# A change to a kernel

A Trainium2 kernel in raw Bass. Each change is traced through the code before it is run; then its result is given, and at the end why.

## The inputs

From the reference program:

~~~python
D_MODEL = 1024
BATCH = 1
SEQ = 256
DEPTH = 2
CHUNK = 64
N_MIXERS = 2
DA_HEADS = 8
DA_HEAD_DIM = 64
DA_V_DIM = 2 * DA_HEAD_DIM
DA_PROJ = 3 * DA_HEADS * 2 * DA_HEAD_DIM
Q_BLOCK = 128
GLA_HEADS = 4
GLA_KEY_WIDTH = D_MODEL // 2
GLA_VAL_WIDTH = D_MODEL
GLA_DK = GLA_KEY_WIDTH // GLA_HEADS
GLA_DV = GLA_VAL_WIDTH // GLA_HEADS
GLA_PROJ = 2 * GLA_KEY_WIDTH + 2 * GLA_VAL_WIDTH
GLA_GATE_RANK = 16
GLA_TAU = 16.0
FFN_DIM = 2816
N_EXPERTS = 8
TOP_K = 2
EXPERT_DIM = 3584
EXPERT_BLOCK = 256
NORM_EPS = 1e-6
kernel_name = "hybrid_diffattn_gla_moe_adaln_encoder"
_drawn_inputs = setup_inputs
def setup_inputs(seed: int = 0) -> dict:
    key = jax.random.key(seed)
    ks = iter(jax.random.split(key, 40))
    n_a = (DEPTH + 1) // 2
    n_b = DEPTH // 2
    D = D_MODEL
    def nrm(shape, scale):
        return jax.random.normal(next(ks), shape, jnp.float32) * scale
    def gain(shape):
        return 1.0 + nrm(shape, 0.05)
    return {
        "x": nrm((BATCH, SEQ, D), 1.0),
        "c": nrm((BATCH, D), 1.0),
        "ada_w": nrm((DEPTH, D, 6 * D), D ** -0.5),
        "ada_b": nrm((DEPTH, 6 * D), 0.02),
        "norm1_g": gain((DEPTH, D)),
        "norm2_g": gain((DEPTH, D)),
        "da_w_in": nrm((n_a, D, DA_PROJ), D ** -0.5),
        "da_q_gain": gain((n_a, 2, DA_HEAD_DIM)),
        "da_k_gain": gain((n_a, 2, DA_HEAD_DIM)),
        "da_lam_q1": nrm((n_a, DA_HEAD_DIM), 0.1),
        "da_lam_k1": nrm((n_a, DA_HEAD_DIM), 0.1),
        "da_lam_q2": nrm((n_a, DA_HEAD_DIM), 0.1),
        "da_lam_k2": nrm((n_a, DA_HEAD_DIM), 0.1),
        "da_subln_g": gain((n_a, DA_V_DIM)),
        "da_w_out": nrm((n_a, DA_HEADS * DA_V_DIM, D), (DA_HEADS * DA_V_DIM) ** -0.5),
        "gla_w_in": nrm((n_b, D, GLA_PROJ), D ** -0.5),
        "gla_w_a1": nrm((n_b, D, GLA_GATE_RANK), D ** -0.5),
        "gla_w_a2": nrm((n_b, GLA_GATE_RANK, GLA_KEY_WIDTH), GLA_GATE_RANK ** -0.5),
        "gla_b_a": nrm((n_b, GLA_KEY_WIDTH), 0.1),
        "gla_out_g": gain((n_b, GLA_DV)),
        "gla_w_out": nrm((n_b, GLA_VAL_WIDTH, D), GLA_VAL_WIDTH ** -0.5),
        "ffn_w1": nrm((n_a, D, FFN_DIM), D ** -0.5),
        "ffn_w3": nrm((n_a, D, FFN_DIM), D ** -0.5),
        "ffn_w2": nrm((n_a, FFN_DIM, D), FFN_DIM ** -0.5),
        "moe_router": nrm((n_b, D, N_EXPERTS), D ** -0.5),
        "moe_w1": nrm((n_b, N_EXPERTS, D, EXPERT_DIM), D ** -0.5),
        "moe_w3": nrm((n_b, N_EXPERTS, D, EXPERT_DIM), D ** -0.5),
        "moe_w2": nrm((n_b, N_EXPERTS, EXPERT_DIM, D), EXPERT_DIM ** -0.5),
    }
def setup_inputs(seed=0):
    import zlib
    import numpy as np
    out = dict(_drawn_inputs(seed))
    spreads = {}
    factors = {'da_k_gain': 3.006, 'da_lam_q1': 6.995, 'da_lam_k1': 8.0}
    for name, (base, spread) in spreads.items():
        noise = np.random.default_rng([zlib.crc32(name.encode()), seed]).standard_normal(out[name].shape)
        drawn = base * np.exp(spread * noise) if base else spread * noise
        out[name] = __import__('jax').numpy.asarray(drawn.astype(out[name].dtype))
    for name, factor in factors.items():
        out[name] = (out[name] * factor).astype(out[name].dtype)
    return out
~~~

## The kernel

This version passes the check below. Parts that the changes do not touch are left out, as marked.

~~~python
import math
from contextlib import ExitStack
import concourse.bass as bass
from concourse import mybir
ALU = mybir.AluOpType
ACT = mybir.ActivationFunctionType
AX_X = mybir.AxisListType.X
F32 = mybir.dt.float32
F32R = mybir.dt.float32r
I32 = mybir.dt.int32
P = 128
D = 1024
S = 256
TT = S // P
KT = D // P
# ... lines 16 to 29 left out
FW = 512
FPC = FW // P
ECW = [1024, 1024, 1024, 512]
# ... lines 33 to 36 left out
SLOTS = 6
SLOT = KT * FW
SUB = 1024
PPC = SLOT // SUB
PIECES = 5
OVER = 4
AHEAD = PIECES - 1
BASE = "ABABCBAB"
KINDS = BASE + "A" * OVER
PLACES = (NE - 1, 3, 1, 4, 0, 5, 2, 6)
HALF = 64
XT = 32
CAPS = {"A": P, "B": HALF, "C": P + XT}
SPREAD_BANKS = {"A": (2, 3, 4, 5), "B": (1, 3, 5, 7), "C": (2, 3, 5, 2)}
def stream_before_experts():
    ada = iter([("ada0", i) for i in range(4, 12)] + [("ada1", i) for i in range(12)])
    order = [("ada0", 2), ("ada0", 0), ("in0", 0), ("in0", 2), ("ada0", 3), ("ada0", 1)]
# ... lines 54 to 68 left out
def stream_of_expert(kind):
    order = []
# ... lines 71 to 78 left out
def build(nc, t):
    order = stream_before_experts()
    index = {key: i for i, key in enumerate(order)}
    PRE = len(order)
    orders = {kind: stream_of_expert(kind) for kind in CAPS}
    PER = len(orders["A"])
# ... lines 85 to 103 left out
    PT_AT = {"A": g_last["w3", 0] + 5, "C": g_last["w3", 1] + 4}
    XPT_AT = PT_AT["C"] + 4
    GAIN_AT = g_last["w3", 1] + 5
# ... lines 107 to 109 left out
    GATHER_AT = g_last["w3", ECH - 1] + 5
    LOW_AT = GATHER_AT + 3
    MORE_IN = 3
    LEFTS = {"A": 0, "B": 2 * PER, "C": 2 * PER // 3}
    GROUPS = [(0,), (1, 2), (3, 4), (5, 6), (7,)] + [(NE + o,) for o in range(OVER)]
    group_in = {group[0] - 1: g for g, group in enumerate(GROUPS) if 0 < group[0] < NE}
    SPLITS = [m for m in range(NE + OVER) if KINDS[m] != "B"]
# ... lines 117 to 124 stand in the diff
    ada_order = [k for k in order if k[0].startswith("ada") and k not in by_columns]
    ada_rank = {k: i + 1 for i, k in enumerate(ada_order)}
    ROOT = {"norm0": 0, "qk": 1, "sub": 9, "norm1": 13, "norm2": 14, "gla": 15, "norm3": 19}
    with ExitStack() as ctx:
        def sb(name, shape, dt=F32):
            return ctx.enter_context(nc.sbuf_tensor(name, shape, dt))
        def sem(name):
            return ctx.enter_context(nc.semaphore(name))
        with ExitStack() as of_mixers:
            def sb_mixer(name, shape):
                return of_mixers.enter_context(nc.sbuf_tensor(name, shape, F32))
            V = sb_mixer("V", [P, TT, D])
# ... lines 137 to 139 left out
            hT = sb_mixer("hT", [P, KT, S])
            halves = sb_mixer("halves", [P, P])
            dist = sb_mixer("dist", [P, S])
# ... lines 143 to 150 stand in the diff
        ident = sb("ident", [P, P])
        ones = sb("ones", [P, P])
        slot_no = sb("slot_no", [P, P])
        NPAR = 8 + 16 + 16 + 96 + 5
        C0, N1, N2, AB, QG = 0, 8, 24, 40, 136
        c_act = sb("c_act", [P, KT])
        lam = sb("lam", [P, 4])
        fold = sb("fold", [P, NE])
        mod = sb("mod", [P, 2, 48])
        ada_acc = sb("ada_acc", [P, 2, 1024])
        cols = sb("cols", [P, 4, KT])
        eps = sb("eps", [P, 4])
        gq = sb("gq", [P, 8])
        rstd = sb("rstd", [P, KT, S])
        with ExitStack() as of_work:
            work = of_work.enter_context(nc.sbuf_tensor("work", [P, 2, 2048], F32))
# ... lines 167 to 187 left out
        h_hi = sb("h_hi", [P, TT, D], F32R)
        Pm = sb("Pm", [P, TT, 2 * P], F32R)
# ... lines 190 to 194 left out
        psum = [ctx.enter_context(nc.psum_tensor(f"bank{i}", [P, 512], F32)) for i in range(8)]
        s_small = sem("s_small")
        s_xin = sem("s_xin")
        s_lamin = sem("s_lamin")
        s_late = sem("s_late")
        s_blank = sem("s_blank")
# ... lines 201 to 206 stand in the diff
        s_constv = sem("s_constv")
        s_tp = sem("s_tp")
        s_par = sem("s_par")
# ... lines 210 to 270 left out
        g_hi = sem("g_hi")
        g_lo = sem("g_lo")
        g_free = sem("g_free")
# ... lines 274 to 325 left out
        s_xt2 = sem("s_xt2")
        s_xa = sem("s_xa")
# ... lines 328 to 334 stand in the diff
        s_sct_end = sem("s_sct_end")
        s_add_end = sem("s_add_end")
# ... lines 337 to 378 left out
        before, lower_e = work[:, 1, 0:P], work[:, 1, P:P + NE * NE].rearrange("p (e o) -> p e o", e=NE)
# ... lines 380 to 382 left out
        hidx = work[:, 1, 512:1024].rearrange("p (b j n) -> p b j n", b=2, j=4)
        xb = work[:, 1, 1024:1536].rearrange("p (k n) -> p k n", k=KT)
# ... lines 385 to 390 stand in the diff
        o_lo = w_hi[:, 1:3, :].rearrange("p b (k s) -> p (b k) s", s=S)
        cmp_a = ada_acc[:, 0, 0:128].rearrange("p (t e o) -> p t e o", t=TT, e=NE)
# ... lines 393 to 425 left out
        def slot_view(i, k, n):
            return ring[:, i % SLOTS, 0:k * n].rearrange("p (k n) -> p k n", k=k)
        def expert_source(e, kind, i):
            what, c, part = orders[kind][i]
            own = slice(e, e + 1) if isinstance(e, int) else bass.ds(e, 1)
            if what == "w2":
                w = t["moe_w2"].rearrange("e (s k p) n -> s e p k n", p=P, k=FPC)
                return w[2 * c + part, own, :, :, :].rearrange("o p k n -> p (o k) n"), FPC, D
            n, c0 = ECW[c], 1024 * c
            if n == 1024:
                w = t["moe_" + what].rearrange("e (h k p) n -> e h p k n", p=P, k=FPC)
                return w[own, part, :, :, c0:c0 + n].rearrange("o p k n -> p (o k) n"), FPC, n
            w = t["moe_" + what].rearrange("e (k p) n -> e p k n", p=P)
            return w[own, :, :, c0:c0 + n].rearrange("o p k n -> p (o k) n"), KT, n
# ... lines 440 to 465 left out
        def p_tiles(h):
            hi, lo = ((w_hi[:, 2, :], w_hi[:, 3, :]), (w_hi[:, 4, :], w_lo[:, 0, :]),
                      (w_lo[:, 3, :], w_lo[:, 4, :]), (hg_1[0][:, 0, :], hg_1[0][:, 1, :]))[h % 4]
            return [w.rearrange("p (k n) -> p k n", k=4) for w in (hi, lo)]
        def pieces_of_fill(f):
            c, g = divmod(f - 16, 2)
            return 4 * c + (4 if c in BY_TOKENS else 2 * g + 2)
        def wait_filled(eng, f):
            if f < 16:
                eng.wait_ge(s_fill, f + 1)
            else:
                eng.wait_ge(g_free, pieces_of_fill(f))
        def o_place(k):
# ... lines 479 to 489 stand in the diff
            group = GROUPS[group_of(m)]
            first = 0 if m == group[0] else CAPS[KINDS[group[0]]]
            return slice(first, first + (HALF if KINDS[m] == "B" else P))
        def further_columns_of(m):
            first = columns_of(m).stop
            return slice(first, first + XT)
        def columns_in(g):
            return sum(CAPS[KINDS[m]] for m in GROUPS[g])
        def is_wide(g):
            return 0 < g < len(GROUPS) - OVER
        def gathered_bank(g, n):
# ... lines 501 to 507 stand in the diff
            return m if m < NE - 1 else m - 1
        def left_no(m, i, h):
            before = sum(LEFTS[KINDS[j]] for j in range(m))
            if KINDS[m] == "B":
                return before + 2 * i + h + 1
            return before + sum(what != "w3" for what, c, part in orders["C"][0:i + 1])
        def slots_done(m, i):
            return left_no(m, i, 1)
        def own_width(c):
# ... lines 517 to 537 stand in the diff
            sp.dma_start(x_rows, t["x"][0].rearrange("(t p) d -> p t d", p=P)).then_inc(s_xin, 16)
            def wait_used(key):
                kind, f = key
                if key in by_columns:
                    sp.wait_ge(s_row, by_columns.index(key) + 1)
                elif kind.startswith("ada"):
                    sp.wait_ge(ada_used, ada_rank[key])
                elif kind in ("w1", "w3", "w2"):
                    sp.wait_ge(lo_done, fpiece[kind, f, ffn_width(f) // P - 1] + 1)
                elif key in gkeys:
                    sp.wait_ge(g_lo, 4 * gkeys.index(key) + 4)
                else:
                    sp.wait_ge(s_fill, 2 * proj_rank[key])
            def load(i, key):
                if i >= SLOTS:
                    wait_used(order[i - SLOTS])
                src, k, n = source(key)
                sp.dma_start(slot_view(i, k, n), src).then_inc(landed[i % SLOTS], 16)
            def load_half(key, half):
                i = index[key]
                src, k, n = source(key)
                own = slice(4 * half, 4 * half + 4)
                signal = landed[i] if half else s_early[in_halves.index(key)]
                sp.dma_start(slot_view(i, k, n)[:, own, :], src[:, own, :]).then_inc(signal, 16)
            for i, key in enumerate(order):
                if key in in_halves:
                    load_half(key, 0)
                else:
                    load(i, key)
                if key == by_columns[3]:
                    for late in in_halves:
                        load_half(late, 1)
                if key == ("w1", 1):
                    sp.wait_ge(s_o, H)
                    sp.dma_start(ba_row[:, :], t["gla_b_a"][0:1, :].to_broadcast([P, 512])).then_inc(s_late, 16)
                    sp.dma_start(wa1[:, :, :], t["gla_w_a1"][0].rearrange("(k p) n -> p k n", p=P)).then_inc(s_late, 16)
                    sp.dma_start(wa2[:, :], t["gla_w_a2"][0]).then_inc(s_late, 16)
            sp.wait_ge(s_blank, 1)
            sp.dma_start(router[:, :, 0:NE], t["moe_router"][0].rearrange("(k p) n -> p k n", p=P)).then_inc(s_router, 16)
# ... lines 577 to 590 stand in the diff
                        ids.append(sp.value_load(ovi[0:1, j:j + 1], min_val=0, max_val=NE - 1))
        @block.gpsimd
        def _(pool):
# ... lines 594 to 633 left out
        def _(pe):
# ... lines 635 to 685 left out
            def half_project(key, ready, token_major, g, parts=(0, 1), inner=range(4)):
# ... lines 687 to 689 left out
                src, signal, base = ready
# ... lines 691 to 724 left out
            def by_halves(c, g, half, parts=(0, 1)):
                key = in_halves[c]
# ... lines 727 to 913 left out
            def ffn_out(f):
                n = ffn_width(f) // P
                for j in range(n):
                    q = fpiece["w2", f, j]
                    pe.wait_ge(s_hidl, f * FPC + j + 1)
# ... lines 919 to 921 left out
                    xhi, xlo = hid_hi[:, buf, j // 2, o:o + S], hid_lo[:, buf, j // 2, o:o + S]
# ... lines 923 to 949 left out
            def by_pieces(c, js=range(4), ks=range(KT)):
                x_hi, x_lo = (hg_hi, hg_lo) if c < 6 else (o_hi, o_lo)
                for j in js:
# ... lines 953 to 965 left out
                    else:
# ... lines 967 to 970 left out
                        for k in ks:
                            if q == 24:
                                pe.wait_ge(s_gn, k + 1)
                            at = k if c < 6 else o_place(k)
# ... lines 975 to 979 left out
                    if ks[-1] == KT - 1:
                        last.then_inc(g_free, 1)
            pe.wait_ge(g_lo, 2)
            for k in range(KT):
                pe.wait_ge(s_h, 16 + k + 1)
                for j in range(2):
# ... lines 986 to 990 left out
                    if k == KT - 1:
                        last.then_inc(g_free, 1)
# ... lines 993 to 1175 left out
            def slots_turned(m):
                if m < NE:
                    pe.wait_ge(s_gs, min(m, 1) + 1)
                if KINDS[m] != "B":
                    for tt in range(TT):
                        nc.tensor.transpose(psum[7][:, tt * P:(tt + 1) * P], Pm[:, tt, columns_of(m)].bitcast(F32), ident[:])
                copies_turned(psum[7], m, columns_of(m), HALF if KINDS[m] == "B" else P).then_inc(s_gg, 1)
            def copies_turned(out, m, own, width):
                for row in range(0, P, width):
                    rows = slice(row, row + width)
                    if width < P:
# ... lines 1187 to 1190 left out
                                  stop=(tt == TT - 1))
                return last
            def further_slots_turned(m):
# ... lines 1194 to 1202 stand in the diff
                    else:
                        pe.wait_ge(s_hdh, ECH * m)
                        pe.wait_ge(s_gl, group_of(m) + 1)
                n, width = (FPC, ECW[c]) if parts_of(c) == 2 else (KT, ECW[c])
                hw = own_width(c)
# ... lines 1208 to 1226 stand in the diff
                pe.wait_ge(s_xr, c + 1)
                bank = psum[6 if c else 5]
                for j in range(own_width(c) // P):
                    last = nc.tensor.transpose(bank[:, j * P:(j + 1) * P], xraw[:, j * P:(j + 1) * P], ident[:])
                last.then_inc(s_xtr, 1)
            def expert(m):
                kind = KINDS[m]
                hosts = 0 < m < NE
                for q in range(EQ):
                    i, p = divmod(q, PPC)
                    what, c, part = orders[kind][i]
# ... lines 1238 to 1262 left out
                    for j in range(SUB // 512):
                        if what == "w2":
                            f = 4 * part + p
                            xs = slice(f * P, (f + 1) * P)
                            xhi, xlo = hid_1[0][:, c % 2, xs], hid_1[1][:, c % 2, xs]
                            out = psum[2 + j]
                            first, end = c == 0 and f == 0, c == ECH - 1 and f == FPC - 1
# ... lines 1270 to 1276 stand in the diff
                            if m:
                                pe.wait_ge(s_gl, group_of(m) + 1)
                            else:
                                pe.wait_ge(s_gl_half, 1)
                        if m == 0 and q == PPC and j == 0:
                            pe.wait_ge(s_gl, 1)
                        cs = slice(j * 512, (j + 1) * 512)
                        mm(out[:, :], xhi, whi[:, cs], start=first, stop=False)
                        mm(out[:, :], xhi, wlo[:, cs], start=False, stop=False)
                        last = mm(out[:, :], xlo, whi[:, cs], start=False, stop=end)
                    last.then_inc(w_free, 1)
                    if kind == "C" and p == PPC - 1 and what == "w1":
# ... lines 1289 to 1317 left out
                    if q == GATHER_AT and m in group_in:
                        if kind == "C":
                            pe.wait_ge(s_hdl, ECH * (m + 1))
                            pe.wait_ge(s_xh, ECH)
                        gather(group_in[m], False)
                    if q == LOW_AT and m in group_in:
# ... lines 1324 to 1330 stand in the diff
                            pe.wait_ge(s_gl, group_of(m) + 1)
                        elif what == "w1":
                            pe.wait_ge(s_esl, ECH * m + c)
                        elif what == "w3":
                            pe.wait_ge(s_ea, ECH * m + c)
                        else:
                            if c == 0:
# ... lines 1338 to 1364 stand in the diff
                        spread(m - 1, "B")
                    if i in LIGHT_TURN:
# ... lines 1367 to 1411 left out
        def _(act):
# ... lines 1413 to 1418 left out
            def rows(dst, r0, src, n):
                act.dma_start(dst[r0:r0 + n, :], src).then_inc(s_small, 16)
# ... lines 1421 to 1441 left out
            def split_up_to(q_end):
                while tiles_done[0] <= min(q_end, FQ - 1):
                    q = tiles_done[0]
                    kind, f, j = fpieces[q]
                    wait_landed(act, index[kind, f])
# ... lines 1447 to 1449 left out
                    A(split_tile(w_hi, q), raw_tile(q), ACT.Copy).then_inc(hi_done, 1)
                    tiles_done[0] += 1
            def shift(n, tiles=range(KT)):
# ... lines 1453 to 1458 left out
                for k in tiles:
                    act.wait_ge(s_hp, 8 * n + k + 1)
                    if n in (1, 2):
                        A(hg_hi[:, k, :], sq[:, k, :], ACT.Identity, bias=mod[:, l, c + k:c + k + 1]).then_inc(s_nr, 1)
# ... lines 1463 to 1467 left out
            def root(dst, src, kind):
                A(dst, src, ACT.Sqrt, bias=eps[:, kind:kind + 1]).then_inc(s_root, 1)
# ... lines 1470 to 1476 left out
            for b in range(4):
                act.wait_ge(s_xt, b + 1)
                A(xT[:, 2 * b:2 * b + 2, :], psum[b][:, :], ACT.Copy).then_inc(s_x, 2)
# ... lines 1480 to 1482 left out
            def take_row(r):
                act.wait_ge(s_row, r + 1)
                A(ada_acc[:, r % 2, (r // 2) * FW:(r // 2 + 1) * FW], psum[ROW_BANKS[r]][:, :],
                  ACT.Copy).then_inc(s_rowe, 1)
# ... lines 1487 to 1522 left out
            def take_map(h):
                act.wait_ge(s_pt, h + 1)
                A(maps[:, h, :], psum[4][:, 0:3 * P], ACT.Copy).then_inc(s_pte, 1)
            def head_out(h):
# ... lines 1527 to 1530 left out
                A(oT[:, h, :], psum[o_bank(h)][:, 0:S], ACT.Copy).then_inc(s_oe, 1)
# ... lines 1532 to 1540 left out
            def p_split():
                h = p_done[0]
                wait_landed(act, index["out0", h % 4 // 2])
# ... lines 1544 to 1551 left out
                A(p_tiles(h)[0], p_raw(h), ACT.Copy).then_inc(p_hi, 1)
                p_done[0] += 1
            def round_heads(g):
                act.wait_ge(s_hn, g + 1)
                A(heads_hi[:, 2 * g:2 * g + 2, :], oT[:, 2 * g:2 * g + 2, :], ACT.Copy).then_inc(s_hr, 1)
# ... lines 1557 to 1616 left out
            for q, (what, f, j) in enumerate(fpieces):
                split_up_to(q + AHEAD)
                if what == "w3":
# ... lines 1620 to 1626 left out
                    A(hid_hi[:, f % 2, j // 2, o:o + S], prod_f[:, g % 4, :], ACT.Copy).then_inc(s_hidh, 1)
            g_done = [0]
            def g_split(q_end):
                while g_done[0] <= min(q_end, GQ - 1):
                    q = g_done[0]
                    if q % 4 == 0:
                        wait_landed(act, index[gkeys[q // 4]])
                    if q == 0:
                        act.wait_ge(w_free, PIECES + fpiece["w2", NCH - 2, FPC - 1] + 1)
                    elif q < GSLOTS:
                        act.wait_ge(w_free, PIECES + FQ)
                    else:
                        act.wait_ge(g_free, q - GSLOTS + 1)
                    if q == 17:
                        act.wait_ge(s_qd, 3)
                    A(g_tiles(q)[0], g_raw(q), ACT.Copy).then_inc(g_hi, 1)
# ... lines 1643 to 1657 left out
            A(a1T, psum[4][0:GLA_RANK, 0:S], ACT.Copy).then_inc(s_a1e, 1)
# ... lines 1659 to 1683 left out
            A(kdt[:, 4:8, :], psum[5][:, :], ACT.Copy).then_inc(s_kde, 1)
# ... lines 1685 to 1690 left out
            def take_head(g):
                act.wait_ge(s_go, g + 1)
                A(rstd[:, 2 * g:2 * g + 2, :], psum[6 + g % 2][:, :], ACT.Square)
                A(oT[:, 2 * g:2 * g + 2, :], psum[6 + g % 2][:, :], ACT.Copy).then_inc(s_goe, 1)
# ... lines 1695 to 1697 left out
            def round_head(g):
                act.wait_ge(s_of, g + 1)
                at = o_place(2 * g)
                A(o_hi[:, at:at + 2, :], oT[:, 2 * g:2 * g + 2, :], ACT.Copy).then_inc(s_oh, 1)
# ... lines 1702 to 1728 left out
            g_split(28)
            def split_to(Q_end, m_end):
                while tiles_done[0] <= min(Q_end, piece_no(m_end, EQ - 1)):
# ... lines 1732 to 1738 stand in the diff
            act.wait_ge(s_gn, 8)
            squares(3, range(0, 2))
            split_to(piece_no(0, 0), 0)
# ... lines 1742 to 1749 left out
            for n in range(4):
                act.wait_ge(s_xt2, n + 1)
                tt, half = divmod(n, 2)
                A(x_acc[:, tt, half * 512:(half + 1) * 512], psum[X_BANKS[n]][:, :], ACT.Copy).then_inc(s_xa, 1)
            shift(3)
            act.wait_ge(s_lgr, 1)
            A(logits, psum[6][:, 0:S], ACT.Copy).then_inc(s_lge, 1)
            for n in range(4):
                act.wait_ge(s_ht, n + 1)
                tt, half = divmod(n, 2)
                A(h_hi[:, tt, half * 512:(half + 1) * 512], psum[H_BANKS[n]][:, :], ACT.Copy).then_inc(s_hth, 1)
            act.wait_ge(s_lgm, 1)
            A(rt[:, 4, :], rt[:, 4, :], ACT.Exp).then_inc(s_rexp, 1)
            link(A(small[:, 1, 15:16], ones[:, 0:1], ACT.Silu))
            def gathered(g):
# ... lines 1765 to 1774 stand in the diff
                last.then_inc(s_gh, 1)
            def take_spread(m, host, n):
# ... lines 1777 to 1780 left out
                A(scattered[:, n % 2, :], psum[SPREAD_BANKS[host][n]][:, :], ACT.Copy).then_inc(s_scb, 1)
            def high_out(m):
                act.wait_ge(s_yt, out_no(m) + 1)
                act.wait_ge(s_gge, m + 1)
                if KINDS[m] == "B":
                    last = A(hid_1[0][:, 0, 0:512], y_raw[:, 0:512], ACT.Copy, scale=gcol[:, 0:1])
                else:
                    for half in range(2):
                        own = slice(half * 512, (half + 1) * 512)
                        last = A(hid_1[0][:, 0, own], y_raw[:, own], ACT.Copy, scale=gcol[:, 0:1])
                if KINDS[m] == "C":
                    act.wait_ge(s_ggxe, 1)
                    last = A(hid_1[0][:, 1, 0:512], y_rawx, ACT.Copy, scale=gcol[:, 1:2])
                last.then_inc(s_yh, 1)
            def take_slots(m):
                act.wait_ge(s_gg, m + 1)
# ... lines 1797 to 1807 stand in the diff
                m_end = m + 1 if m + 1 < NE and KINDS[m + 1] != "B" else m
                split_to(piece_no(m, AHEAD - 1), m_end)
                for q in range(EQ):
                    i, p = divmod(q, PPC)
# ... lines 1812 to 1816 left out
                    if q in SILU_AT[kind]:
# ... lines 1818 to 1824 left out
                        if kind == "C":
                            act.wait_ge(slot_left, slots_done(m, last_slot["C"]["w1", c]))
                            if c:
                                act.wait_ge(s_xtr, c)
                            A(xraw[:, 0:own_width(c)], psum[4][:, 0:own_width(c)], ACT.Copy).then_inc(s_xr, 1)
                    if q - 1 in TURN_AT:
# ... lines 1831 to 1836 left out
                        if kind == "C":
# ... lines 1838 to 1840 left out
                            A(hidx[:, turn % 2, 0:js, :], turned[:, :, 0:2 * XT], ACT.Silu).then_inc(s_xs, 1)
                    if q == PT_AT[kind] + 1:
                        take_slots(m)
                    if q == XPT_AT + 1 and kind == "C":
                        act.wait_ge(s_ggx, 1)
                        A(PmTX[:, :], psum[7][:, 0:S], ACT.Copy)
                        A(gcol[:, 1:2], psum[7][:, S:S + 1], ACT.Copy).then_inc(s_ggxe, 1)
# ... lines 1848 to 1856 left out
            def light(m):
# ... lines 1858 to 1860 left out
                for c in range(ECH):
                    act.wait_ge(slot_left, slots_done(m, last_slot["B"]["w1", c]))
# ... lines 1863 to 1865 left out
                    A(hidb[:, c % 2, 0:own_width(c)], psum[4][:, 0:own_width(c)], ACT.Copy).then_inc(s_hdh, 1)
                    if c == 0:
                        take_slots(m)
            def high_end():
                act.wait_ge(s_gge, NE)
                for half in range(2):
                    rows = slice(half * HALF, (half + 1) * HALF)
                    act.wait_ge(s_yt_end, half + 1)
                    A(hid_1[0][rows, 0, 0:512], y_raw[rows, 0:512], ACT.Copy, scale=gcol[rows, 0:1]).then_inc(s_yh_end, 1)
# ... lines 1875 to 1911 left out
        def _(dve):
# ... lines 1913 to 1938 left out
            def ada_steps(count):
                for _ in range(count):
                    chunk, k = divmod(ada_done[0], KT)
                    key = ada_order[chunk]
# ... lines 1943 to 1945 left out
                    if k == 0:
                        wait_landed(dve, index[key])
# ... lines 1948 to 1979 left out
            def normalise(n, tiles=range(KT)):
                r = sq[:, 0, :] if n == 3 else rstd[:, 0, :]
                if n == 3:
                    dve.wait_ge(g_free, GQ)
# ... lines 1984 to 2061 left out
            def low_heads(g):
                dve.wait_ge(s_hr, g + 1)
                pair = slice(2 * g, 2 * g + 2)
# ... lines 2065 to 2152 left out
            def low_hidden(k):
                dve.wait_ge(s_nr, k + 1)
                v.scalar_tensor_tensor(hg_lo[:, k, :], sq[:, k, :], mod[:, 0, 24 + k:25 + k],
                                       hg_hi[:, k, :].bitcast(F32), ALU.add, ALU.subtract).then_inc(s_h, 1)
# ... lines 2157 to 2194 left out
            def low_h(k):
                dve.wait_ge(s_nr, 8 + k + 1)
                v.scalar_tensor_tensor(hg_lo[:, k, :], sq[:, k, :], mod[:, 1, k:k + 1],
                                       hg_hi[:, k, :].bitcast(F32), ALU.add, ALU.subtract).then_inc(s_h, 1)
# ... lines 2199 to 2276 left out
            def low_head(g):
                dve.wait_ge(s_oh, g + 1)
                at = o_place(2 * g)
                v.tensor_tensor(o_lo[:, at:at + 2, :], oT[:, 2 * g:2 * g + 2, :],
                                o_hi[:, at:at + 2, :].bitcast(F32), ALU.subtract).then_inc(s_gn, 2)
# ... lines 2282 to 2429 left out
            def split_to(Q_end, m_end):
                while tiles_done[0] <= min(Q_end, piece_no(m_end, EQ - 1)):
                    Q = tiles_done[0]
                    r, q = divmod(Q - FQ, EQ)
                    dve.wait_ge(hi_done, Q + 1)
                    v.tensor_tensor(w_lo[:, moe_slot(Q), :], raw_piece(SPLITS[r], q), w_hi[:, moe_slot(Q), :].bitcast(F32),
                                    ALU.subtract).then_inc(lo_done, 1)
                    tiles_done[0] += 1
            def gathered(g):
# ... lines 2439 to 2441 left out
                    dve.wait_ge(s_gt, 2 * g + 2)
                for n in range(4 if is_wide(g) else 2):
# ... lines 2444 to 2450 stand in the diff
                    for m in GROUPS[g]:
                        if KINDS[m] == "B":
# ... lines 2453 to 2459 stand in the diff
                last.then_inc(s_gl, 1)
            def scaled_half(dst, bank, half):
                rows = slice(half * HALF, (half + 1) * HALF)
                return v.tensor_tensor(dst[rows, :], psum[bank][rows, :], g2bc[rows, half * 512:(half + 1) * 512], ALU.mult)
            def raw_out(m):
                if KINDS[m] != "A":
                    dve.wait_ge(slot_left, slots_done(m, PER - 1))
                if KINDS[m] != "B":
                    dve.wait_ge(w_free, PIECES + piece_no(m, EQ - 1) + 1)
                for half in range(2):
                    own = slice(half * 512, (half + 1) * 512)
                    if KINDS[m] == "B":
# ... lines 2472 to 2488 left out
            def out_end():
# ... lines 2490 to 2501 left out
                dve.wait_ge(slot_left, slots_done(NE - 1, PER - 1))
# ... lines 2503 to 2510 left out
            def expert(m):
# ... lines 2512 to 2515 left out
                for q in range(EQ):
# ... lines 2517 to 2528 left out
                    if q - 1 in TURN_AT:
# ... lines 2530 to 2537 left out
                        if kind == "C":
# ... lines 2539 to 2542 left out
                            v.tensor_tensor(own, own, turned[:, :, 2 * XT:4 * XT], ALU.mult).then_inc(s_xh, 1)
# ... lines 2544 to 2559 left out
            def light(m):
                raw_out(m - 1)
                low_out(m - 1)
                for c in range(ECH):
                    own = silu_e[:, 0, 0:own_width(c)]
                    dve.wait_ge(s_esl, ECH * m + c + 1)
                    dve.wait_ge(slot_left, slots_done(m, last_slot["B"]["w3", c]))
# ... lines 2567 to 2623 left out
~~~

## The check

Each version is built for the chip and then run in the instruction-level simulator with its race detector on. The run must end, and the outputs must be finite and agree with the reference within bounds. A version can fail by a data race, a semaphore race, a deadlock, NaN or inf, wrong values, a read of memory that it has not written, or a refusal by the build. The simulator fills memory that was never written with NaN and refuses most reads of bytes that still belong to an earlier tile.

## Change 1, to the kernel above

~~~diff
--- before.py
+++ after.py
@@ -117,8 +117,12 @@
     rank_of = {m: r for r, m in enumerate(SPLITS)}
     gkeys = [("in1", c) for c in range(6)] + [("out1", c) for c in range(2)]
     GQ = 4 * len(gkeys)
+    IN1 = [key for key in gkeys if key[0] == "in1"]
     BY_TOKENS = (2, 3)
     GSLOTS = 3
+    HALVES = 2 * SLOTS
+    BESIDE = ("x",)
+    HOMES = list(range(8)) + [HALVES + i for i in range(len(BESIDE))] + list(range(8, HALVES))
     proj_rank = {k: i + 1 for i, k in enumerate([k for k in order if k[0][:-1] in ("in", "out")])}
     by_columns = [k for k in order[0:6] if k[0] == "ada0"]
     in_halves = [k for k in order[0:6] if k[0] == "in0"]
@@ -143,8 +147,12 @@
             maps = sb_mixer("maps", [P, H, 3 * P])
         w_hi = sb("w_hi", [P, PIECES, SUB], F32R)
         w_lo = sb("w_lo", [P, PIECES, SUB], F32R)
-        hg_hi = sb("hg_hi", [P, KT, S], F32R)
-        hg_lo = sb("hg_lo", [P, KT, S], F32R)
+        with ExitStack() as of_norms:
+            hg_hi = of_norms.enter_context(nc.sbuf_tensor("hg_hi", [P, KT, S], F32R))
+            hg_lo = of_norms.enter_context(nc.sbuf_tensor("hg_lo", [P, KT, S], F32R))
+        tokens_hi = sb("tokens_hi", [P, 1, SUB], F32R)
+        beside_x = sb("beside_x", [P, 2 * SUB])
+        tokens_lo = sb("tokens_lo", [P, 1, SUB], F32R)
         hid_hi = sb("hid_hi", [P, 2, 2, FW], F32R)
         hid_lo = sb("hid_lo", [P, 2, 2, FW], F32R)
         ring = sb("ring", [P, SLOTS, SLOT])
@@ -201,6 +209,7 @@
         s_router = sem("s_router")
         landed = [sem(f"landed{i}") for i in range(SLOTS)]
         landed_second = [sem(f"landed_second{i}") for i in range(SLOTS)]
+        landed_beside = [sem(f"landed_beside{i}") for i in range(len(BESIDE))]
         s_ada = sem("s_ada")
         ada_used = sem("ada_used")
         s_const = sem("s_const")
@@ -328,7 +337,6 @@
         s_sct = sem("s_sct")
         s_scb = sem("s_scb")
         s_add = sem("s_add")
-        s_out = sem("s_out")
         s_yt_end = sem("s_yt_end")
         s_yh_end = sem("s_yh_end")
         s_eye_end = sem("s_eye_end")
@@ -385,6 +393,7 @@
         xc = work[:, 1, 1536:1792].rearrange("p (k n) -> p k n", k=KT)
         y_rawx = silu_e[:, 1, :]
         hid_1 = [w[:, :, :, :].rearrange("p c b n -> p c (b n)") for w in (hid_hi, hid_lo)]
+        beside = (beside_x,)
         hg_1 = [w[:, :, :].rearrange("p (b k) s -> p b (k s)", b=2) for w in (hg_hi, hg_lo)]
         heads_hi, heads_lo = [w[:, :, :, :].rearrange("p c b (h s) -> p (c b h) s", s=S) for w in (hid_hi, hid_lo)]
         o_hi = h_hi[:, :, :].rearrange("p t (k s) -> p (t k) s", s=S)
@@ -479,11 +488,18 @@
             return (k + 4) % KT
         def moe_slot(Q):
             return (Q + 2) % PIECES
-        def ring_slot(m, i):
-            return PRE + m * PER + i
+        def half_no(m, i, h):
+            return 2 * (m * PER + i) + h
+        def home(n):
+            at = HOMES[n % len(HOMES)]
+            return (PRE + at // 2) % SLOTS, at % 2, at - HALVES
+        def half_view(n, k, width):
+            r, h, further = home(n)
+            tile = beside[further] if further >= 0 else ring[:, r, h * 2 * SUB:(h + 1) * 2 * SUB]
+            return tile[:, 0:k * width].rearrange("p (k n) -> p k n", k=k)
         def raw_piece(m, q):
             i, p = divmod(q, PPC)
-            return ring[:, ring_slot(m, i) % SLOTS, p * SUB:(p + 1) * SUB]
+            return half_view(half_no(m, i, p // 2), 2, SUB)[:, p % 2, :]
         def group_of(m):
             return next(g for g, group in enumerate(GROUPS) if m in group)
         def columns_of(m):
@@ -501,7 +517,7 @@
             width = columns_in(g)
             return psum[(0, 1, 6, 7)[n]][:, 0:2 * width].rearrange("p (k c) -> p k c", k=2)
         def tokens_of(w, m, n):
-            return w[:, m % 2, :].rearrange("p (k c) -> p k c", k=KT)[:, 2 * n:2 * n + 2, :]
+            return w[:, 0, :].rearrange("p (k c) -> p k c", k=KT)[:, 2 * n:2 * n + 2, :]
         def piece_no(m, q):
             return FQ + rank_of[m] * EQ + q
         def out_no(m):
@@ -517,21 +533,23 @@
             return ECW[c] // 2
         def wait_landed(eng, i):
             eng.wait_ge(landed[i % SLOTS], 16 * (i // SLOTS + 1))
-        def wait_half(eng, at, h):
-            if h == 0:
-                wait_landed(eng, at)
-            else:
-                eng.wait_ge(landed_second[at % SLOTS], 16 * (at // SLOTS + 1 - len(range(at % SLOTS, PRE, SLOTS))))
-        def wait_left(eng, at, h):
-            m, i = divmod(at - PRE, PER)
+        def arrived(n):
+            r, h, further = home(n)
+            return landed_beside[further] if further >= 0 else (landed, landed_second)[h][r]
+        def wait_half(eng, n):
+            r, h, further = home(n)
+            before = len(range(r, PRE, SLOTS)) if further < 0 and h == 0 else 0
+            eng.wait_ge(arrived(n), 16 * (before + n // len(HOMES) + 1))
+        def wait_left(eng, n):
+            pair, h = divmod(n - len(HOMES), 2)
+            m, i = divmod(pair, PER)
             if KINDS[m] != "B":
                 eng.wait_ge(lo_done, piece_no(m, PPC * i + 2 * h + 1) + 1)
             if KINDS[m] != "A":
                 eng.wait_ge(slot_left, left_no(m, i, h))
-        def load_expert_half(eng, at, h, src, k, n):
-            own = slice(h * k // 2, (h + 1) * k // 2)
-            arrived = (landed, landed_second)[h][at % SLOTS]
-            eng.dma_start(slot_view(at, k, n)[:, own, :], src[:, own, :]).then_inc(arrived, 16)
+        def load_expert_half(eng, n, src, k, width):
+            own = slice(n % 2 * k // 2, (n % 2 + 1) * k // 2)
+            eng.dma_start(half_view(n, k // 2, width), src[:, own, :]).then_inc(arrived(n), 16)
         block = ctx.enter_context(nc.Block())
         @block.sync
         def _(sp):
@@ -577,14 +595,16 @@
             ids = [0]
             for m in range(NE):
                 for i in range(PER):
-                    at = ring_slot(m, i)
-                    if at - SLOTS < PRE:
-                        wait_used(order[at - SLOTS])
-                    src, k, n = expert_source(ids[m], KINDS[m], i)
+                    src, k, width = expert_source(ids[m], KINDS[m], i)
                     for h in range(2):
-                        if at - SLOTS >= PRE:
-                            wait_left(sp, at - SLOTS, h)
-                        load_expert_half(sp, at, h, src, k, n)
+                        n = half_no(m, i, h)
+                        if n >= len(HOMES):
+                            wait_left(sp, n)
+                        elif HOMES[n] >= HALVES:
+                            sp.wait_ge(g_free, 4 * len(IN1))
+                        elif h == 0:
+                            wait_used(order[PRE - SLOTS + HOMES[n] // 2])
+                        load_expert_half(sp, n, src, k, width)
                     if m == 0 and i >= PER - NE + 1:
                         j = len(ids)
                         sp.wait_ge(s_places, 1)
@@ -1194,9 +1214,9 @@
                 pe.wait_ge(s_gge, m + 1)
                 copies_turned(psum[7], m, further_columns_of(m), XT).then_inc(s_ggx, 1)
             def further_up(m, c, part):
-                at = [ring_slot(m, orders["C"].index((what, c, part))) for what in ("w1", "w3")]
-                wait_half(pe, at[1], 0)
-                wait_half(pe, at[1], 1)
+                at = [half_no(m, orders["C"].index((what, c, part)), 0) for what in ("w1", "w3")]
+                wait_half(pe, at[1])
+                wait_half(pe, at[1] + 1)
                 if part == 0:
                     if c:
                         pe.wait_ge(s_xr, c)
@@ -1208,19 +1228,20 @@
                 for kk in range(n):
                     k = 4 * part + kk
                     for g in range(4):
-                        w = slot_view(at[g // 2], n, width)
-                        last = mm(psum[4][XT * g:XT * (g + 1), 0:hw], xc[:, k, :], w[:, kk, g % 2 * hw:(g % 2 + 1) * hw],
+                        w = half_view(at[g // 2] + kk // (n // 2), n // 2, width)[:, kk % (n // 2), :]
+                        last = mm(psum[4][XT * g:XT * (g + 1), 0:hw], xc[:, k, :], w[:, g % 2 * hw:(g % 2 + 1) * hw],
                                   start=(k == 0), stop=(k == KT - 1))
                 last.then_inc(slot_left, 1)
             def further_down(m, c, part):
-                w = slot_view(ring_slot(m, orders["C"].index(("w2", c, part))), FPC, D)
+                at = half_no(m, orders["C"].index(("w2", c, part)), 0)
                 pe.wait_ge(s_xh, c + 1)
                 for p in range(PPC):
+                    w = half_view(at + p // 2, 2, D)[:, p % 2, :]
                     h, j = (part, p) if parts_of(c) == 2 else divmod(p, 2)
                     for half in range(2):
                         g = 2 * half + p % 2
                         last = mm(psum[5][XT * g:XT * (g + 1), :], hidx[:, c % 2, j, XT * h:XT * (h + 1)],
-                                  w[:, p, half * 512:(half + 1) * 512], start=(c == 0 and part == 0 and p < 2),
+                                  w[:, half * 512:(half + 1) * 512], start=(c == 0 and part == 0 and p < 2),
                                   stop=(c == ECH - 1 and p >= 2))
                 last.then_inc(slot_left, 1)
             def further_turned(m, c):
@@ -1270,7 +1291,7 @@
                         else:
                             k, o = (4 * part + p, j) if parts_of(c) == 2 else (2 * p + j, 0)
                             xs = slice(k * P, (k + 1) * P)
-                            xhi, xlo = hg_1[0][:, m % 2, xs], hg_1[1][:, m % 2, xs]
+                            xhi, xlo = tokens_hi[:, 0, xs], tokens_lo[:, 0, xs]
                             out = psum[(0 if what == "w1" else 6) + o]
                             first, end = k == 0, k == KT - 1
                         if q == 0 and j == 0:
@@ -1324,7 +1345,7 @@
                         gather(group_in[m], True)
             def light(m):
                 for i in range(PER):
-                    at = ring_slot(m, i)
+                    at = half_no(m, i, 0)
                     what, c, part = orders["B"][i]
                     if part == 0:
                         if what == "w1" and c == 0:
@@ -1338,27 +1359,27 @@
                                 pe.wait_ge(s_scb, 4 * m)
                             pe.wait_ge(s_hdh, ECH * m + c + 1)
                     if what == "w2":
-                        w = slot_view(at, FPC, D)
                         for p in range(PPC):
+                            w = half_view(at + p // 2, 2, D)[:, p % 2, :]
                             if p % 2 == 0:
-                                wait_half(pe, at, p // 2)
+                                wait_half(pe, at + p // 2)
                             h, j = (part, p) if parts_of(c) == 2 else divmod(p, 2)
                             x = hidb[:, c % 2, j * P + h * HALF:j * P + (h + 1) * HALF]
                             for half in range(2):
-                                last = mm(psum[2][half * HALF:(half + 1) * HALF, :], x, w[:, p, half * 512:(half + 1) * 512],
+                                last = mm(psum[2][half * HALF:(half + 1) * HALF, :], x, w[:, half * 512:(half + 1) * 512],
                                           start=(c == 0 and part == 0 and p == 0), stop=(c == ECH - 1 and p == PPC - 1))
                             if p % 2:
                                 last.then_inc(slot_left, 1)
                     else:
                         n, hw = FPC if parts_of(c) == 2 else KT, own_width(c)
-                        w = slot_view(at, n, ECW[c])
                         for kk in range(n):
                             k = 4 * part + kk
+                            w = half_view(at + kk // (n // 2), n // 2, ECW[c])[:, kk % (n // 2), :]
                             if kk % (n // 2) == 0:
-                                wait_half(pe, at, kk // (n // 2))
+                                wait_half(pe, at + kk // (n // 2))
                             for h in range(2):
                                 last = mm(psum[0 if what == "w1" else 6][h * HALF:(h + 1) * HALF, 0:hw], xb[:, k, :],
-                                          w[:, kk, h * hw:(h + 1) * hw], start=(k == 0), stop=(k == KT - 1))
+                                          w[:, h * hw:(h + 1) * hw], start=(k == 0), stop=(k == KT - 1))
                             if (kk + 1) % (n // 2) == 0:
                                 last.then_inc(slot_left, 1)
                     if i == 1:
@@ -1732,7 +1753,7 @@
                     Q = tiles_done[0]
                     r, q = divmod(Q - FQ, EQ)
                     if q % 2 == 0:
-                        wait_half(act, ring_slot(SPLITS[r], q // PPC), q % PPC // 2)
+                        wait_half(act, half_no(SPLITS[r], q // PPC, q % PPC // 2))
                     act.wait_ge(w_free, Q + 1)
                     A(w_hi[:, moe_slot(Q), :], raw_piece(SPLITS[r], q), ACT.Copy).then_inc(hi_done, 1)
                     tiles_done[0] += 1
@@ -1765,10 +1786,10 @@
                 act.wait_ge(s_gt, 2 * g + 1)
                 for n in range(4 if is_wide(g) else 2):
                     if not is_wide(g):
-                        last = A(hg_1[0][:, GROUPS[g][0] % 2, n * 512:(n + 1) * 512], psum[n][:, :], ACT.Copy)
+                        last = A(tokens_hi[:, 0, n * 512:(n + 1) * 512], psum[n][:, :], ACT.Copy)
                         continue
                     for m in GROUPS[g]:
-                        own = xb[:, 2 * n:2 * n + 2, :] if KINDS[m] == "B" else tokens_of(hg_1[0], m, n)
+                        own = xb[:, 2 * n:2 * n + 2, :] if KINDS[m] == "B" else tokens_of(tokens_hi, m, n)
                         last = A(own, gathered_bank(g, n)[:, :, columns_of(m)], ACT.Copy)
                         if KINDS[m] == "C":
                             last = A(xc[:, 2 * n:2 * n + 2, :], gathered_bank(g, n)[:, :, further_columns_of(m)], ACT.Copy)
@@ -1797,11 +1818,11 @@
                 A(PmT[:, :], psum[7][:, 0:S], ACT.Copy)
                 A(gcol[:, 0:1], psum[7][:, S:S + 1], ACT.Copy).then_inc(s_gge, 1)
             def load_over(e, m, i):
-                at = ring_slot(m, i)
-                src, k, n = expert_source(e, "A", i)
+                src, k, width = expert_source(e, "A", i)
                 for h in range(2):
-                    wait_left(act, at - SLOTS, h)
-                    load_expert_half(act, at, h, src, k, n)
+                    n = half_no(m, i, h)
+                    wait_left(act, n)
+                    load_expert_half(act, n, src, k, width)
             def expert(m, over=None):
                 kind = KINDS[m]
                 hosts = 0 < m < NE
@@ -2444,7 +2465,7 @@
                     if not is_wide(g):
                         if g == 0 and n == 1:
                             dve.wait_ge(s_gt, 2)
-                        last = v.tensor_copy(hg_1[1][:, GROUPS[g][0] % 2, n * 512:(n + 1) * 512], psum[6 + n][:, :])
+                        last = v.tensor_copy(tokens_lo[:, 0, n * 512:(n + 1) * 512], psum[6 + n][:, :])
                         if g == 0 and n == 0:
                             last.then_inc(s_gl_half, 1)
                         continue
@@ -2453,7 +2474,7 @@
                             own = xb[:, 2 * n:2 * n + 2, :]
                             last = v.tensor_tensor(own, own, gathered_bank(g, n)[:, :, columns_of(m)], ALU.add)
                         else:
-                            last = v.tensor_copy(tokens_of(hg_1[1], m, n), gathered_bank(g, n)[:, :, columns_of(m)])
+                            last = v.tensor_copy(tokens_of(tokens_lo, m, n), gathered_bank(g, n)[:, :, columns_of(m)])
                         if KINDS[m] == "C":
                             own = xc[:, 2 * n:2 * n + 2, :]
                             last = v.tensor_tensor(own, own, gathered_bank(g, n)[:, :, further_columns_of(m)], ALU.add)
~~~

### Trace

1. Hunks in order.
- Constants: `IN1` (6 keys), `HALVES` = 12, `BESIDE` = ("x",), `HOMES` = [0..7, 12, 8, 9, 10, 11], 13 entries.
- `hg_hi` and `hg_lo` move into a closed `of_norms` stack. `tokens_hi`, `beside_x` and `tokens_lo` follow it.
- `landed_beside` is added and `s_out` removed; `beside` is a tuple of one tile.
- `ring_slot` gives way to `half_no`, `home` and `half_view`; `raw_piece` is rewritten.
- `tokens_of` loses its `m % 2` buffer.
- `wait_half`, `wait_left` and `load_expert_half` are counted in halves.
- The SP expert load loop is rewritten.
- PE `further_up`, `further_down`, `expert` and `light` use half views and the token tiles.
- ACT `split_to`, `gathered` and `load_over`, and DVE `gathered`, follow suit.

2. Space. `hg_hi` is 8*256*4 = 8192 B per partition, as is `hg_lo`: 16384 B. The new tiles are 4096 + 8192 + 4096 = 16384 B. If the freed range is reused, the total does not grow. `beside_x` then lies over the second half of `hg_hi` and the first half of `hg_lo`, `tokens_hi` over the first half of `hg_hi`, and `tokens_lo` over the second half of `hg_lo`.

3. Can one token buffer serve where `m % 2` gave two? KINDS is A B A B C B A B, then AAAA. `group_in` maps 0 to group 1, 2 to group 2, 4 to group 3, 6 to group 4. Expert 0 reads the tokens, and the gather for (1,2) comes at `GATHER_AT = g_last["w3", ECH - 1] + 5`, after its last w3 piece. Expert 1 is B and uses `xb`; expert 2 reads the new tokens. The same holds for 4 and 6. ACT writes after `act.wait_ge(s_gt, 2 * g + 1)`, raised by a PE gather issued behind the w1 and w3 matmuls, and matmuls complete in program order. The w2 pieces read `hid_1`. For the experts in `group_in` this is closed by `s_gt`. The calls that gather the overflow groups are left out, so those stay undecided.

4. Home arithmetic. Half n = 0 has home 0: ring slot PRE % 6, first half. n = 7 has home 7: slot (PRE+3) % 6, second half. n = 8 has 12: `beside_x`. n = 9 has home 8: slot (PRE+4) % 6, first half. n = 10 has home 9, its second half. n = 11 has home 10: slot (PRE+5) % 6, first half. n = 12 has home 11, its second half. n = 13 is home 0 again, so `wait_left` with n - 13 = 0 refers to the previous occupant. With n = 22, 22 - 13 = 9 gives pair 4, h 1, again the right half. The reuse waits agree with the homes.

5. Arrival counts. For home 8, `before` counts PRE loads of that slot on `landed`, and n // 13 + 1 adds one for n = 9. For a second half, `before` is 0 on `landed_second`. For the side tile it is 0. The counts match the increments in number.

6. View shapes. With k = 8, n = 512, a half holds 4*512 = 2048 elements; with k = 4, n = 1024, it is 2*1024 = 2048. `raw_piece` takes row `p % 2` of a 2 by 1024 view, which is the same flat 1024 elements. `further_up` uses `at + kk // (n // 2)`, right for n = 4 and n = 8. No access leaves a tile.

7. Side tile, first write at n = 8. It waits `g_free` at 24, that is 4 * 6 pieces of in1. `by_pieces` reads `hg_hi`/`hg_lo` for c < 6 and raises `g_free` once per piece, so 24 covers those reads if in1 comes first. The PE lines for the `wa1` product are left out, so its place relative to piece 23 is not settled.

8. First occupancy of the ring. Old code: `if at - SLOTS < PRE: wait_used(order[at - SLOTS])` before both halves of each slot. New code: n >= 13 goes to `wait_left`; `HOMES[n] >= HALVES` waits `g_free`; `elif h == 0` calls `wait_used(order[PRE - SLOTS + HOMES[n] // 2])`. Here h is the parity of n, not of the home. Do they agree? For n = 0, 2, 4, 6 yes: homes 0, 2, 4, 6 wait on order[PRE-6] to order[PRE-3]. Homes 1, 3, 5, 7 follow behind those waits.

9. The trips after the single side half:
- n = 8: h = 0, waits `g_free` >= 24, writes `beside_x`.
- n = 9: h = 1, home 8. No branch is taken. The DMA into the first half of slot (PRE+4) % 6 is issued with no wait for order[PRE-2].
- n = 10: h = 0, home 9. It waits `wait_used(order[PRE-2])`, one DMA too late.
- n = 11: h = 1, home 10. It has no wait for order[PRE-1].
- n = 12: h = 0, home 11. It waits for order[PRE-1], again after n = 11.

10. Does an earlier wait cover order[PRE-2]? The tail of `order` is left out, but the last weights used before the experts are gkeys 6 and 7, ("out1", 0) and ("out1", 1), so they very probably end the stream. Then n = 6 waits for `g_lo` >= 24, n = 8 for `g_free` >= 24, and order[PRE-2] needs `g_lo` >= 28. ACT splits pieces 24 to 27 of that slot after `g_free` >= q - GSLOTS + 1: 22, 23, 24, 25. Piece 26 may therefore begin only at the value that releases n = 9, and piece 27 after it. PE's 24th increment depends on no split of 25 to 27.

11. Does the overlap reach those pieces' bytes? `by_pieces` runs j over 4 pieces and k over KT within each, so a piece is presumably 128 columns of all eight k rows, touching both halves of the slot. `g_raw` is left out. Were pieces contiguous instead, 24 and 25 would fill the first half, and their reads on DVE are still not ordered before `g_free` 24.

12. Side effect: n = 11 also raises `landed` of its slot with no order against ACT's `wait_landed` for out1 1, so a semaphore race is a second possible report. Issue order on SP gives no completion order either; the Trainium skill's DMA page says only the completion semaphore does.

13. Weighing. The DMA of half 9 over raw out1 weights still being split comes first, right after `g_free` reaches 24, long before any output. The unordered read and write should be flagged as a data race; the semaphore report and wrong values rank behind. What could save it is an unseen order of the stream whose last keys were used before. The forecast is a failure by data race in the ring.

Verdict before the run: it fails with a data race (chance of passing: 7 in 100).

### Result

The version failed with a data race.

~~~text
RaceCondition: Single-core race (core 0)
WRITE(ring) without proper synchronization with prior op READ(ring) which is DVE instruction #575, but this WRITE is only synchronized with DVE instructions through #568. The current op is SDMA packets on HWDGE queue of SP (qSPDynamicHW) engines 0,1,2,3,4,5,6,7,8,9,10,11,12,13,14,15 (#74 on engine 0).
Prior Instruction I-17503 : DVE TensorTensor wait:S[g_hi]>=25 out=[dt.float32r@hid_lo_set:[[2048, 128], [1, 1024]]] in=[dt.float32@ring_set+8192:[[24576, 128], [512, 8], [1, 128]], dt.float32@hid_hi_set:[[2048, 128], [1, 1024]]] op=AluOpType.subtract  update:S[g_lo]++1
Current Instruction I-185 :  SP DMACopy out=[dt.float32@ring_set+8192:[[24576, 128], [1024, 2], [1, 1024]]] in=[dt.float32@in_moe_w1_set+918528:[[3584, 128], [458752, 2], [1, 1024]]] queue=qSPDynamicHW mode=Copy oob_is_err=True cce_op=AluOpType.bypass single_packet=False ant_dge_precooked=True  update:S[landed2]+=16
~~~

## Trying a fix

Step 9 found it: half 9 (SP I-185, `landed2`, ring offset 8192) is written while DVE I-17503, the split behind `g_hi` 25, still reads out1. The first-use wait must follow home parity, which also mends half 11; the other parity tests count correctly.

~~~diff
--- before.py
+++ after.py
@@ -603,5 +603,5 @@
                         elif HOMES[n] >= HALVES:
                             sp.wait_ge(g_free, 4 * len(IN1))
-                        elif h == 0:
+                        elif HOMES[n] % 2 == 0:
                             wait_used(order[PRE - SLOTS + HOMES[n] // 2])
                         load_expert_half(sp, n, src, k, width)
~~~

Homes 8 and 10 now wait for the last use of their slots before halves 9 and 11 are issued, and homes 9 and 11 follow on SP. The earlier stream used the same waits, so a deadlock is unlikely, and no count or space total moves. The remaining risk is a fault hidden so far: a late read of `hg_hi` or `hg_lo` behind `g_free` 24, or an overflow gather into the single token buffer. Chance of passing: 77 in 100.

The patched version passed the check.

The pass confirms that the moved wait closes the reported race and that nothing behind it fails in the simulator; the patched version was not run on a chip. The patch cures the fault and keeps the whole change. It gives up only the overlap of halves 9 and 11 with the last out1 splits, which was the fault itself. The wait for half 11 was not tested apart from that for half 9.

## Why change 1 failed

The deciding rule is in the code: a ring half may be overwritten only after its last reader signals, so the wait belongs to the place and not to the load that fills it. Before the change, `wait_used(order[at - SLOTS])` ran ahead of both halves of a slot. A chip would be exposed too (not run): by the Trainium skill's DMA page, the issuing sequencer makes a semaphore wait and the DMA engines make none, so nothing holds this write back.

The trace in hindsight. The forecast was right, and steps 8 and 9 decided it, with the exact half. Step 10 guessed that the out1 keys end the stream, and step 11 guessed the column layout of `g_raw`; the message bears out the place of ("out1", 0) by its slot and the column layout by its strided read, while the place of ("out1", 1) stays an inference, as that part of `order` is left out. The semaphore race of step 12 was not reported; by the code, the moved wait, for half 11, closes it too. Steps 3 and 7 left the overflow gathers and the `wa1` product open, and the pass of the patched version gives no report against them in the simulator.

To carry over. When a change permutes buffer halves or inserts an odd number of extra places, check that each first write is issued behind the wait for the place it overwrites, whatever the parity of the load that fills it; an earlier wait on the same issuing engine may serve. Run the trips just after the inserted place by hand.
